# A change to a kernel

A Trainium2 kernel in Tile. Each change is traced through the code before it is run; then its result is given, and at the end why.

## The inputs

From the reference program:

~~~python
D_MODEL = 2048
BATCH = 1
SEQ = 256
DEPTH = 4
CHUNK = 64
Q_BLOCK = 128
N_MIXERS = 3
N_A = (DEPTH + 2) // 3
N_B = (DEPTH + 1) // 3
N_C = DEPTH // 3
PLE_DIM = 256
ROPE_THETA = 10000.0
EPS = 1e-6
DA_HEAD_DIM = 128
DA_V_DIM = 2 * DA_HEAD_DIM
DA_HEADS = D_MODEL // DA_V_DIM
DA_WIDTH = DA_HEADS * DA_V_DIM
MLA_NOPE = 128
MLA_ROPE = 64
MLA_V = 128
MLA_HEADS = D_MODEL // MLA_V
MLA_Q_RANK = 512
MLA_KV_RANK = 512
MLA_WIDTH = MLA_HEADS * MLA_V
LRU_WIDTH = D_MODEL
LRU_BLOCKS = 8
LRU_BLOCK = LRU_WIDTH // LRU_BLOCKS
CONV_WIDTH = 4
LRU_C = 8.0
kernel_name = "hybrid_diffattn_mla_rglru_streaming"
F32 = jnp.float32
~~~

The reference program's inputs, by name, type and shape:

~~~text
x: float32 [1, 256, 2048]
p: float32 [4, 1, 256, 256]
positions: int32 [1, 256]
norm_gain: float32 [4, 2048]
a_w_in: float32 [2, 2048, 8192]
a_q_norm: float32 [2, 128]
a_k_norm: float32 [2, 128]
a_lambda_q1: float32 [2, 128]
a_lambda_k1: float32 [2, 128]
a_lambda_q2: float32 [2, 128]
a_lambda_k2: float32 [2, 128]
a_sub_norm: float32 [2, 256]
a_w_out: float32 [2, 2048, 2048]
b_w_in: float32 [1, 2048, 3136]
b_cq_norm: float32 [1, 512]
b_ckv_norm: float32 [1, 512]
b_w_uq: float32 [1, 512, 3072]
b_w_ukv: float32 [1, 512, 4096]
b_q_nope_norm: float32 [1, 128]
b_q_rope_norm: float32 [1, 64]
b_k_nope_norm: float32 [1, 128]
b_k_rope_norm: float32 [1, 64]
b_w_out: float32 [1, 2048, 2048]
c_w_in: float32 [1, 2048, 4096]
c_conv_w: float32 [1, 4, 2048]
c_conv_b: float32 [1, 2048]
c_w_a: float32 [1, 8, 256, 256]
c_b_a: float32 [1, 2048]
c_w_x: float32 [1, 8, 256, 256]
c_b_x: float32 [1, 2048]
c_lambda: float32 [1, 2048]
c_w_out: float32 [1, 2048, 2048]
ple_norm: float32 [4, 2048]
ple_w_gate: float32 [4, 2048, 2048]
ple_w_proj: float32 [4, 256, 2048]
~~~

## The kernel

This version passes the check below. Parts that the changes do not touch are left out, as marked.

~~~python
import math
from contextlib import ExitStack
import concourse.bass as bass
import concourse.tile as tile
from concourse import mybir
from concourse._compat import with_exitstack
from concourse.masks import make_identity
F32 = mybir.dt.float32
F32R = mybir.dt.float32r
I32 = mybir.dt.int32
AF = mybir.ActivationFunctionType
ALU = mybir.AluOpType
AX = mybir.AxisListType
PSUM = bass.MemoryType.PSUM
D = 2048
NT = 256
DEPTH = 4
KT = D // 128
EPS = 1e-6
NEG = -1e30
MAGIC = 12582912.0
V_NORM = 0
V_PLE = V_NORM + 64
V_CONVW = V_PLE + 64
V_CONVB = V_CONVW + 64
V_BA = V_CONVB + 16
V_BX = V_BA + 16
V_LAM = V_BX + 16
V_CQ = V_LAM + 16
V_CKV = V_CQ + 4
V_QN = V_CKV + 4
V_KN = V_QN + 1
V_INV = V_KN + 1
V_POS = V_INV + 64
V_N = V_POS + 2
def two_pi_parts():
    parts = []
    e = 96
    rest = 497805226624462170461043889244
    for _ in range(5):
        top = rest.bit_length() - 12
        m = rest >> top
        parts.append(float(m) * 2.0 ** (top - e))
        rest -= m << top
    return parts
class Build:
    VERBOSE = False
    RAW = 4
    def __init__(self, ctx, tc, A, out):
        self.tc, self.nc, self.A, self.out = tc, tc.nc, A, out
        pool = lambda name, bufs=1, **kw: ctx.enter_context(tc.tile_pool(name=name, bufs=bufs, **kw))
# ... lines 52 to 54 left out
        self.wk = pool("work")
# ... lines 56 to 58 left out
        self.X = [self.cp.tile([128, KT, 512], F32R, name=f"X{i}") for i in range(2)]
        self.units = []
# ... lines 61 to 71 left out
    def unit(self, src, n, run, need=((), ())):
        self.units.append([src, n, run, need])
    def weave(self, u, n):
        self.woven[u] = n
    def order(self):
        u = 0
        while u < len(self.units):
            n = self.woven.get(u, 1)
            self.seq += [(v, i) for i in range(2) for v in range(u, u + n)]
            u += n
    def dma(self, i, cuts=1, between=None):
        if i < len(self.seq):
            u, j = self.seq[i]
            src, n = self.units[u][0:2]
            h = n // 2
            r = self.raw_p.tile([128, 1024], F32, tag="raw", name="raw")
            for o in range(0, h, h // cuts):
                a = j * h + o
                self.nc.sync.dma_start(out=r[:, o:o + h // cuts], in_=src[:, a:a + h // cuts])
                if between is not None and o == 0:
                    between()
            self.raws[i] = r
    def half(self, i):
        return self.units[self.seq[i][0]][1] // 2
    def prep_hi(self, i, cuts=1):
        if i < len(self.seq):
            h = self.half(i)
            wh = self.w_p.tile([128, 1024], F32R, tag="wh", name="wh")
            for o in range(0, h, h // cuts):
                s = slice(o, o + h // cuts)
                self.nc.scalar.activation(out=wh[:, s], in_=self.raws[i][:, s], func=AF.Copy)
            self.preps[i] = [wh]
    def prep_lo(self, i, cuts=1, between=None):
        if i < len(self.seq):
            h = self.half(i)
            wl = self.w_p.tile([128, 1024], F32R, tag="wl", name="wl")
# ... lines 108 to 117 left out
    def kview(w, n):
        return lambda k: w[:, k * n:(k + 1) * n]
    def spawn(self, gen):
        self.side.append(gen)
    def set(self, name):
        self.flags[name] = self.it
    def ready(self, name):
        return self.flags.get(name, 1 << 30) < self.it
# ... lines 126 to 144 left out
    def run_gens(gens):
        for g in list(gens):
            try:
                next(g)
            except StopIteration:
                gens.remove(g)
# ... lines 151 to 166 left out
    def post(self, fn, need=None):
        self.posts.append((need, fn()))
    def mm(self, out, lhsT, rhs, start, stop):
        self.nc.tensor.matmul(out=out, lhsT=lhsT, rhs=rhs, start=start, stop=stop)
    def bank(self):
        return self.ps_m.tile([128, 512], F32, tag="mm", name="mm")
    def sbank(self):
        return self.ps_s.tile([128, 512], F32, tag="sd", name="sd")
    def small(self, n, tag):
        return self.sm.tile([128, n], F32, tag=tag, name=tag)
    def a_half(self, ps, i, wh, wl, X):
        h, l = self.kview(wh, 128), self.kview(wl, 128)
        for k in range(8):
            x = X[:, 8 * i + k, :]
            if i == 1 and k == 7:
                self.mm(ps[:, 0:256], l(k), x[:, 0:256], False, False)
                self.mm(ps[:, 0:512], h(k), x, False, True)
            else:
                self.mm(ps[:, 0:512], h(k), x, i == 0 and k == 0, False)
                self.mm(ps[:, 0:256], l(k), x[:, 0:256], False, False)
    def a_half_flat(self, ps, i, wh, wl, X):
        h, l = self.kview(wh, 128), self.kview(wl, 128)
        for k in range(8):
            x = X[:, 8 * i + k, :]
            self.mm(ps[:, 0:256], h(k), x[:, 256:512], i == 0 and k == 0, False)
            self.mm(ps[:, 0:256], l(k), x[:, 0:256], False, False)
            self.mm(ps[:, 0:256], h(k), x[:, 0:256], False, i == 1 and k == 7)
    def a_unit(self, src, X, done, need=((), ()), first=None, flat=False):
        st = {}
        def run(i, wh, wl):
            if i == 0:
                if first is not None:
                    first()
                st["ps"] = self.bank()
            (self.a_half_flat if flat else self.a_half)(st["ps"], i, wh, wl, X)
            if i == 1:
                done(st["ps"])
        self.unit(src, 2048, run, need)
    def b_half(self, ps, wh, wl, X, k0, first, last):
        h, l = self.kview(wh, 512), self.kview(wl, 512)
        for k in range(2):
            for tt in range(2):
                xh = X[:, k0 + k, tt * 128:tt * 128 + 128]
                xl = X[:, k0 + k, 256 + tt * 128:256 + tt * 128 + 128]
                self.mm(ps[tt], xl, h(k), first and k == 0, False)
                self.mm(ps[tt], xh, h(k), False, False)
                self.mm(ps[tt], xh, l(k), False, last and k == 1)
    def split(self, X, k, src, gain=None, n=1, e=None):
        nc = self.nc
        if n == 1 and len(src.shape) == 2:
            hi, lo = X[:, k, 0:256], X[:, k, 256:512]
        else:
            hi, lo = X[:, k:k + n, 0:256], X[:, k:k + n, 256:512]
        if gain is None:
            nc.scalar.activation(out=hi, in_=src, func=AF.Copy)
            nc.vector.tensor_tensor(out=lo, in0=src, in1=hi.bitcast(F32), op=ALU.subtract)
        else:
            if e is None:
                nc.scalar.activation(out=hi, in_=src, func=AF.Copy, scale=gain)
            else:
                e.tensor_scalar(out=hi, in0=src, scalar1=gain, scalar2=None, op0=ALU.mult)
            nc.vector.scalar_tensor_tensor(
                out=lo, in0=src, scalar=gain, in1=hi.bitcast(F32), op0=ALU.mult, op1=ALU.subtract)
    def rsqrt(self, y, v):
        self.nc.gpsimd.tensor_tensor(out=y, in0=v, in1=self.nhalf[:, 0:v.shape[1]], op=ALU.pow)
    def acc_sq(self, acc, src, first, e=None):
        nc = self.nc
        if first:
            nc.scalar.activation(out=acc, in_=src, func=AF.Square)
        else:
            t = self.wk.tile([128, 256], F32, tag="sq", name="sq", bufs=2)
            nc.scalar.activation(out=t, in_=src, func=AF.Square)
            (e or nc.gpsimd).tensor_tensor(out=acc, in0=acc, in1=t, op=ALU.add)
    def token_rstd(self, acc, n, key):
        nc = self.nc
        ps = self.sbank()
        for tt in range(2):
            self.mm(ps[:, tt:tt + 1], acc[:, tt * 128:tt * 128 + 128], self.ones[:, 0:1], True, True)
        v, y = (self.small(2, s) for s in ("ncv", "ncy" + key))
        nc.vector.tensor_scalar(out=v, in0=ps[:, 0:2], scalar1=1.0 / n, scalar2=EPS, op0=ALU.mult, op1=ALU.add)
        self.rsqrt(y, v)
        return y
    def norm_rows(self, acc, n, flag):
        nc = self.nc
        y = self.token_rstd(acc, n, "r")
        r = self.wk.tile([128, 256], F32, tag="rstdB", name="rstdB", bufs=2)
        for tt in range(2):
# ... lines 254 to 256 left out
        ps = self.sbank()
# ... lines 258 to 261 left out
    def norm_cols(self, acc, n, key, flag):
        y = self.token_rstd(acc, n, key)
        y2 = self.small(2, "nc2" + key)
        self.nc.gpsimd.tensor_tensor(out=y2, in0=y, in1=y, op=ALU.mult)
        setattr(self, "rs_" + key, (y, y2))
        self.flags[flag] = self.it - 1
        return
        yield
    def setup(self):
        nc, A = self.nc, self.A
        cp = self.cp
        self.hT = cp.tile([128, KT, NT], F32, name="hT")
        self.vec = cp.tile([128, V_N], F32, name="vec")
        self.ident = cp.tile([128, 128], F32, name="ident")
        self.ones = cp.tile([128, 128], F32, name="ones")
        self.cos = cp.tile([128, 2, 64], F32, name="cos")
        self.sin = cp.tile([128, 2, 64], F32, name="sin")
        self.pos_i = self.vec[:, V_POS:V_POS + 2].bitcast(I32)
        self.inv = self.vec[:, V_INV:V_INV + 64]
        self.CS = cp.tile([128, 4, 2, 128], F32, name="CS")
        self.nhalf = cp.tile([128, 16], F32, name="nhalf")
# ... lines 283 to 312 left out
    def warm(self, n):
        ps = self.sbank()
        for _ in range(n):
            self.mm(ps[:, 0:128], self.ones, self.ones, True, True)
    def first_split(self, a, b, e=None):
        for k in range(a, b):
            self.split(self.X[0], k, self.hT[:, k, :], self.vec[:, k:k + 1], e=e)
            self.set(("x", 0, k))
    def first_rest(self):
        for a in (6, 10, 14):
            self.first_split(a, min(a + 4, KT))
            yield
    def load_xt(self):
        i = len(self.xt)
        t = self.wk.tile([128, 1024], F32, tag="ABDD"[i], name="xt", bufs=(1, 1, 2, 2)[i])
        self.nc.sync.dma_start(out=t, in_=self.A["xt"][i])
        self.xt.append(t)
# ... lines 330 to 351 left out
        self.rs_h = (y, y2)
        self.set("rs0")
    def new_acc(self):
        return self.wk.tile([128, 256], F32, tag="acc", name="acc", bufs=2)
    def load_da_rows(self, j):
        self.rows = self.wk.tile([128, 1024], F32, tag="C", name="rows")
        self.nc.sync.dma_start(out=self.rows, in_=self.A["da_rows"][j:j + 1, :].to_broadcast([128, 1024]))
    def trig(self):
        nc = self.nc
        v = nc.vector
        tr = self.wk.tile([128, 5, 128], F32, tag="G", name="trig", bufs=2)
# ... lines 363 to 367 left out
        for tt in range(2):
# ... lines 369 to 392 left out
    def rope_tables(self, idx, gain, half):
        v = self.nc.gpsimd
        st = 64 // half
        C = self.CS[:, 2 * idx, :, 0:2 * half]
        S = self.CS[:, 2 * idx + 1, :, 0:2 * half]
# ... lines 398 to 406 left out
    def rope(self, o, src, idx, tt, nb, half, tmp):
        v = self.nc.vector
        d = 2 * half
        C = self.CS[:, 2 * idx, tt, 0:d].unsqueeze(1).to_broadcast([128, nb, d])
        S = self.CS[:, 2 * idx + 1, tt, 0:d]
        s1 = S[:, 0:half].unsqueeze(1).to_broadcast([128, nb, half])
        s2 = S[:, half:d].unsqueeze(1).to_broadcast([128, nb, half])
        v.tensor_tensor(out=tmp[:, :, 0:half], in0=src[:, :, half:d], in1=s1, op=ALU.mult)
        v.tensor_tensor(out=tmp[:, :, half:d], in0=src[:, :, 0:half], in1=s2, op=ALU.mult)
        v.tensor_tensor(out=o, in0=src, in1=C, op=ALU.mult)
        v.tensor_tensor(out=o, in0=o, in1=tmp, op=ALU.add)
    def da_consts(self, j, layer):
# ... lines 419 to 426 left out
        t = self.wk.tile([128, 2, 128], F32, tag="sq", name="lamt", bufs=2)
# ... lines 428 to 434 left out
        self.sub = self.wk.tile([128, 256], F32, tag="sub", name="sub")
        v.tensor_scalar(out=self.sub, in0=r[:, 768:1024], scalar1=1.0 - lam_init, scalar2=None, op0=ALU.mult)
        self.set(f"dac{layer}")
    def da_layer(self, j, layer, X, Y):
        W = self.A["a_w_in"]
        st = {}
        for hp in range(4):
            for part in "qkvg":
                for c in range(4):
                    g = (hp * 4 + "qkvg".index(part)) * 4 + c
                    def run(i, wh, wl, hp=hp, part=part, c=c):
                        if c == 0 and i == 0:
                            st["ps"] = [self.bank(), self.bank()]
                            if hp == 0 and part == "q":
                                self.spawn(self.da_consts(j, layer))
                        self.b_half(st["ps"], wh, wl, X, 4 * c + 2 * i, c == 0 and i == 0, c == 3 and i == 1)
                        if c == 3 and i == 1:
                            ps = st["ps"]
                            if part == "q":
                                self.keys += 1
                                self.hpst = {"key": self.keys}
                                self.spawn(self.da_attn(layer, hp, self.hpst, Y))
                            f = {"q": self.da_qk, "k": self.da_qk, "v": self.da_v, "g": self.da_g}[part]
                            self.spawn(f(layer, part, self.hpst, ps))
                    need = [[("x", layer, 4 * c + 2 * i + 1)] for i in range(2)] if hp == 0 and part == "q" else ((), ())
                    self.unit(W[j * 64 + g], 2048, run, need)
    def sumsq(self, ps, nb, d, out):
        nc = self.nc
        for tt in range(2):
            t = self.wk.tile([128, nb * d], F32, tag="r0", name="sqt", bufs=2)
            nc.scalar.activation(out=t, in_=ps[tt][:, 0:nb * d], func=AF.Square)
            nc.vector.tensor_reduce(out=out[:, tt * nb:tt * nb + nb], in_=t.rearrange("p (b d) -> p b d", d=d),
                                    axis=AX.X, op=ALU.add)
    def block_inv(self, ss, nb, d, rs, name, mul2=1.0):
        p = self.nc.gpsimd
        rs1, rs2 = (r.unsqueeze(2).to_broadcast([128, 2, nb]) for r in rs)
        w, y = (self.small(2 * nb, s) for s in ("biv", name))
        blocks = lambda x: x.rearrange("p (t b) -> p t b", t=2)
        p.tensor_tensor(out=blocks(w), in0=blocks(ss), in1=rs2, op=ALU.mult)
        p.tensor_scalar(out=w, in0=w, scalar1=1.0 / (d * mul2), scalar2=EPS / mul2, op0=ALU.mult, op1=ALU.add)
        self.rsqrt(y, w)
        p.tensor_tensor(out=blocks(y), in0=blocks(y), in1=rs1, op=ALU.mult)
        return y
    def transposes(self, dst, srcs, scale=None):
        nc = self.nc
        nb = dst.shape[1]
        for b0 in range(0, nb, 2):
# ... lines 482 to 487 left out
            src = ps.rearrange("p (b t) -> p b t", b=2)
            if scale is None:
                nc.scalar.activation(out=o, in_=src, func=AF.Copy)
            else:
                nc.scalar.activation(out=o, in_=src, func=AF.Copy, scale=scale)
    def da_qk(self, layer, part, st, ps):
        nc = self.nc
# ... lines 495 to 498 left out
        idx = 0 if part == "q" else 1
        inv = self.block_inv(ss, 4, 128, self.rs_h, "inv" + part, 2.0 ** -7 if part == "q" else 1.0)
        st["inv" + part] = inv
        rot = self.wk.tile([128, 2, 4, 128], F32, tag="G", name="rot", bufs=2)
        o = [rot[:, 0], rot[:, 1]]
        for tt in range(2):
            tmp = self.wk.tile([128, 4, 128], F32, tag="r3", name="rtmp")
# ... lines 506 to 508 left out
        if part == "k":
            for tt in range(2):
                nc.gpsimd.tensor_tensor(out=o[tt], in0=o[tt], op=ALU.mult,
                                        in1=inv[:, tt * 4:tt * 4 + 4].unsqueeze(2).to_broadcast([128, 4, 128]))
        yield
        yield
        T = self.wk.tile([128, 4, 256], F32, tag="A" if part == "q" else "B", name=part + "T")
        self.transposes(T, [x.rearrange("p b d -> p (b d)") for x in o])
        st[part + "T"] = T
        self.flags[st["key"], part] = self.it
    def da_v(self, layer, part, st, ps):
        V = self.wk.tile([128, 2, 512], F32, tag="C", name="V")
        for tt in range(2):
            self.nc.scalar.activation(out=V[:, tt, :], in_=ps[tt], func=AF.Copy, scale=self.rs_h[0][:, tt:tt + 1])
        st["V"] = V
        self.flags[st["key"], "v"] = self.it
        return
        yield
    def da_g(self, layer, part, st, ps):
        g = self.wk.tile([128, 2, 512], F32, tag="D", name="sg", bufs=2)
        for tt in range(2):
            self.nc.scalar.activation(out=g[:, tt, :], in_=ps[tt], func=AF.Silu, scale=self.rs_h[0][:, tt:tt + 1])
        for tt in range(2):
            x = g[:, tt, :].rearrange("p (h e) -> p h e", h=2)
            self.nc.vector.tensor_tensor(out=x, in0=x, in1=self.sub.unsqueeze(1).to_broadcast([128, 2, 256]),
                                         op=ALU.mult)
        st["g"] = g
        self.flags[st["key"], "g"] = self.it
        return
        yield
    def softmax_part(self, ps, E, nk, blocks, s, nb, scale=None, scales=None):
        nc, v = self.nc, self.nc.vector
        n = len(blocks)
        P = ps[:, 0:n * nk].rearrange("p (b k) -> p b k", k=nk)
        v.memset(P[0:64, :, nk - 64:nk], NEG)
# ... lines 544 to 546 left out
        if scales is None:
            v.tensor_scalar(out=nb_, in0=mx, scalar1=-scale, scalar2=None, op0=ALU.mult)
        else:
            v.scalar_tensor_tensor(out=nb_, in0=mx, scalar=-1.0, in1=scales, op0=ALU.mult, op1=ALU.mult)
        for i, b in enumerate(blocks):
            nc.scalar.activation(out=E[:, b, 0:nk], in_=P[:, i, :], func=AF.Exp, bias=nb_[:, i:i + 1],
                                 scale=scale if scales is None else scales[:, i:i + 1], accum_out=s[:, b:b + 1])
    def da_attn(self, layer, hp, st, Y):
        nc, v = self.nc, self.nc.vector
# ... lines 556 to 560 left out
        E0 = self.wk.tile([128, 4, 128], F32, tag="E0", name="E0")
        E1 = self.wk.tile([128, 4, 256], F32, tag="E1", name="E1")
        ps = self.sbank()
        for b in range(4):
            self.mm(ps[:, b * 128:b * 128 + 128], qT[:, b, 0:128], kT[:, b, 0:128], True, True)
        self.softmax_part(ps, E0, 128, range(4), s[:, 0:4], 0, scales=inv[:, 0:4])
        yield
        for b0 in (0, 2):
            ps = self.sbank()
            for b in (0, 1):
                self.mm(ps[:, b * 256:b * 256 + 256], qT[:, b0 + b, 128:256], kT[:, b0 + b, :], True, True)
            self.softmax_part(ps, E1, 256, (b0, b0 + 1), s[:, 4:8], 0, scales=inv[:, 4 + b0:6 + b0])
            yield
        rec = self.small(8, "srec")
        v.reciprocal(out=rec, in_=s)
        cc = self.small(4, "cc")
        sv = s.rearrange("p (a c) -> p a c", c=2)
        rv = rec.rearrange("p (a c) -> p a c", c=2)
        v.scalar_tensor_tensor(out=cc, in0=sv[:, :, 0], scalar=self.nlam, in1=rv[:, :, 1], op0=ALU.mult, op1=ALU.mult)
        for j in range(2):
            for tt, E in ((0, E0), (1, E1)):
                v.scalar_tensor_tensor(out=E[:, 2 * j, :], in0=E[:, 2 * j + 1, :], scalar=cc[:, 2 * tt + j:2 * tt + j + 1],
                                       in1=E[:, 2 * j, :], op0=ALU.mult, op1=ALU.add)
        yield
        WT = self.wk.tile([128, 2, 384], F32, tag="P", name="WT")
        for j in range(2):
            ps = self.sbank()
            nc.tensor.transpose(ps[:, 0:128], E0[:, 2 * j, :], self.ident)
            nc.tensor.transpose(ps[:, 128:256], E1[:, 2 * j, 0:128], self.ident)
            nc.tensor.transpose(ps[:, 256:384], E1[:, 2 * j, 128:256], self.ident)
            nc.scalar.activation(out=WT[:, j, :], in_=ps[:, 0:384], func=AF.Copy)
        yield
        while not self.ready((key, "v")):
            yield
        V = st["V"]
        o = [self.sbank(), self.sbank()]
        so = self.small(4, "so")
        for j in range(2):
            e = slice(j * 256, j * 256 + 256)
            self.mm(o[0][:, e], WT[:, j, 0:128], V[:, 0, e], True, True)
        for j in range(2):
            e = slice(j * 256, j * 256 + 256)
            self.mm(o[1][:, e], WT[:, j, 128:256], V[:, 0, e], True, False)
            self.mm(o[1][:, e], WT[:, j, 256:384], V[:, 1, e], False, True)
        for tt in range(2):
            for j in range(2):
                t = self.wk.tile([128, 256], F32, tag="sq", name="osq", bufs=2)
                nc.scalar.activation(out=t, in_=o[tt][:, j * 256:j * 256 + 256], func=AF.Square,
                                     accum_out=so[:, 2 * tt + j:2 * tt + j + 1])
        w, y = (self.small(4, n) for n in ("ow", "oy"))
        r0 = rv[:, :, 0]
        g_ = nc.gpsimd
        g_.tensor_tensor(out=w, in0=so, in1=r0, op=ALU.mult)
        g_.tensor_tensor(out=w, in0=w, in1=r0, op=ALU.mult)
        g_.tensor_scalar(out=w, in0=w, scalar1=1.0 / 256, scalar2=EPS, op0=ALU.mult, op1=ALU.add)
        self.rsqrt(y, w)
        g_.tensor_tensor(out=y, in0=y, in1=r0, op=ALU.mult)
        yield
        while not self.ready((key, "g")):
            yield
        g = st["g"]
        for tt in range(2):
            for j in range(2):
                e = slice(j * 256, j * 256 + 256)
                v.scalar_tensor_tensor(out=g[:, tt, e], in0=o[tt][:, e], scalar=y[:, 2 * tt + j:2 * tt + j + 1],
                                       in1=g[:, tt, e], op0=ALU.mult, op1=ALU.mult)
        yield
        for f0 in (0, 2):
            ps = self.sbank()
            for f in range(2):
                for tt in range(2):
                    nc.tensor.transpose(ps[:, f * 256 + tt * 128:f * 256 + tt * 128 + 128],
                                        g[:, tt, (f0 + f) * 128:(f0 + f + 1) * 128], self.ident)
            self.split(Y, 4 * hp + f0, ps.rearrange("p (f t) -> p f t", f=2), n=2)
        self.set(("y", layer, hp))
    def mla_layer(self, layer, X, Y):
        A = self.A
        nc, v = self.nc, self.nc.vector
        XC = Y[:, 8:16, :]
        ms = {}
        def a_unit(src, fn, flag, need=((), ()), first=None):
            self.a_unit(src, X, lambda ps: self.post(lambda: fn(ps), flag), need, first)
        def lat(m):
            def fn(ps):
                c = self.fold(ps, "cl")
                v.tensor_tensor(out=c, in0=c, in1=self.rstdB, op=ALU.mult)
                yield
                if m < 8:
                    col = V_CQ + m
                    self.split(XC, m, c, self.vec[:, col:col + 1])
                    self.set(("xc", m))
                    key = "q" if m < 4 else "kv"
                    if m % 4 == 0:
                        ms["acc" + key] = self.new_acc()
                    self.acc_sq(ms["acc" + key], c, m % 4 == 0)
                    if m % 4 == 3:
                        self.pre.append(self.norm_cols(ms["acc" + key], 512, "c" + key, "rsc" + key))
                else:
                    self.spawn(self.mla_kpe(c))
            return fn
        def gate(m):
            def fn(ps):
                if m % 4 == 0:
                    ms["sg"] = self.wk.tile([128, 4, 256], F32, tag="D", name="sgT", bufs=2)
                    ms["sgs", m // 4] = ms["sg"]
                c = self.fold(ps, "cl")
                v.tensor_tensor(out=c, in0=c, in1=self.rstdB, op=ALU.mult)
                sg = ms["sg"]
                yield
                nc.scalar.activation(out=sg[:, m % 4, :], in_=c, func=AF.Silu)
                if m % 4 == 3:
                    self.set(("sg", m // 4))
# ... lines 673 to 677 left out
        def proj(src, k0, fn):
            st = {}
            def run(i, wh, wl):
                if i == 0:
                    st["ps"] = [self.bank(), self.bank()]
                self.b_half(st["ps"], wh, wl, XC, k0 + 2 * i, i == 0, i == 1)
                if i == 1:
                    self.spawn(fn(st["ps"]))
            self.unit(src, 2048, run, [[("xc", k0 + 3)], ()])
        def hg(i):
            def start(ps):
                self.spawn(self.mla_attn(i, ms, Y))
                return self.mla_nope(ps, i, "q", ms)
            proj(A["b_uq"][[0, 2, 3, 5][i]], 0, start)
            if i % 2 == 0:
                proj(A["b_uq"][[1, 0, 4][i]], 0, lambda ps: self.mla_pe(ps, i, ms))
            proj(A["b_ukv"][2 * i], 4, lambda ps: self.mla_nope(ps, i, "k", ms))
            proj(A["b_ukv"][2 * i + 1], 4, lambda ps: self.mla_v(ps, i, ms))
        def gates(r):
            for m in r:
                a_unit(A["b_gate"][m], gate(m), f"rs{layer}")
# ... lines 699 to 707 left out
    def fold(self, ps, tag):
        c = self.wk.tile([128, 256], F32, tag=tag, name=tag, bufs=2)
        self.nc.scalar.activation(out=c, in_=ps[:, 256:512], func=AF.Copy)
        self.nc.vector.tensor_tensor(out=c, in0=ps[:, 0:256], in1=c, op=ALU.add)
        return c
    def mla_consts(self):
        nc, v = self.nc, self.nc.vector
        self.qkg = self.small(1, "qkg")
        v.tensor_tensor(out=self.qkg, in0=self.vec[:, V_QN:V_QN + 1], in1=self.vec[:, V_KN:V_KN + 1], op=ALU.mult)
        r = self.wk.tile([128, 128], F32, tag="sub", name="mrows")
        nc.gpsimd.dma_start(out=r, in_=self.A["mla_rows"].to_broadcast([128, 128]))
        yield
        yield
        self.rope_tables(0, r[:, 0:64], 32)
        self.rope_tables(1, r[:, 64:128], 32)
        self.set("mlac")
    def mla_kpe(self, c):
        nc, v = self.nc, self.nc.vector
        yield
        ps = self.sbank()
        for tt in range(2):
            nc.tensor.transpose(ps[:, tt * 128:tt * 128 + 128], c[:, tt * 128:tt * 128 + 128], self.ident)
        src = ps[:, 0:256].rearrange("p (t d) -> p t d", t=2)[:, :, 0:64]
        kp3 = self.wk.tile([128, 3, 2, 64], F32, tag="E0", name="kp3")
# ... lines 732 to 738 left out
        z = self.wk.tile([128, 2, 2, 128], F32, tag="r3", name="kpz")
# ... lines 740 to 742 left out
        for tt in range(2):
# ... lines 744 to 750 left out
        ps = self.sbank()
# ... lines 752 to 755 left out
        self.kpeT = self.wk.tile([128, 2, NT], F32, tag="xp", name="kpeT")
        nc.scalar.activation(out=self.kpeT.rearrange("p e t -> p (e t)"), in_=ps, func=AF.Copy)
        self.set("kpe")
    def mla_nope(self, ps, i, part, ms):
# ... lines 760 to 767 left out
        x = self.wk.tile([128, 2, 512], F32, tag="G", name="nope", bufs=2)
        for tt in range(2):
            nc.scalar.activation(out=x[:, tt, :], in_=ps[tt], func=AF.Copy)
        yield
        for tt in range(2):
# ... lines 773 to 776 left out
        T = self.wk.tile([128, 4, 256], F32, tag="A" if part == "q" else "B", name=part + "nT")
# ... lines 778 to 780 left out
    def mla_pe(self, ps, i, ms):
# ... lines 782 to 787 left out
        rot = self.wk.tile([128, 2, 8, 64], F32, tag="G", name="prot", bufs=2)
        o = [rot[:, 0], rot[:, 1]]
        for tt in range(2):
            nc.scalar.activation(out=o[tt], in_=ps[tt].rearrange("p (b d) -> p b d", d=64), func=AF.Copy)
        for tt in range(2):
            yield
            tmp = self.wk.tile([128, 8, 64], F32, tag="r3", name="ptmp")
# ... lines 795 to 798 left out
        T = self.wk.tile([128, 4, 256], F32, tag="H", name="peT")
# ... lines 800 to 803 left out
    def mla_v(self, ps, i, ms):
        while not self.ready("rsckv"):
            yield
        V = self.wk.tile([128, 2, 512], F32, tag="C", name="mV")
        for tt in range(2):
            self.nc.scalar.activation(out=V[:, tt, :], in_=ps[tt], func=AF.Copy, scale=self.rs_ckv[0][:, tt:tt + 1])
        ms["v", i] = V
        self.set(("v", i))
    def mla_attn(self, i, ms, Y):
        nc, v = self.nc, self.nc.vector
        scale = 192.0 ** -0.5
# ... lines 815 to 819 left out
        E0 = self.wk.tile([128, 4, 128], F32, tag="E0", name="mE0")
        E1 = self.wk.tile([128, 4, 256], F32, tag="E1", name="mE1")
        def scores1(h0):
            ps = self.sbank()
            for h in (h0, h0 + 1):
                o = ps[:, (h - h0) * 256:(h - h0) * 256 + 256]
                self.mm(o, qT[:, h, 128:256], kT[:, h, :], True, False)
                self.mm(o, pT[:, ph + h // 2, 128:256], kp[:, h % 2, :], False, True)
            self.softmax_part(ps, E1, 256, (h0, h0 + 1), s[:, 4:8], 0, scale=scale)
        rec = self.small(8, "srec")
        def normalise(h0):
            for tt, E in ((0, E0), (1, E1)):
                c = slice(tt * 4 + h0, tt * 4 + h0 + 2)
                v.reciprocal(out=rec[:, c], in_=s[:, c])
                for h in (h0, h0 + 1):
                    v.tensor_scalar(out=E[:, h, :], in0=E[:, h, :], scalar1=rec[:, tt * 4 + h:tt * 4 + h + 1],
                                    scalar2=None, op0=ALU.mult)
        PT = self.wk.tile([128, 4, 384], F32, tag="P", name="PT")
        def transpose_p(h0):
            for h in (h0, h0 + 1):
                ps = self.sbank()
                nc.tensor.transpose(ps[:, 0:128], E0[:, h, :], self.ident)
                nc.tensor.transpose(ps[:, 128:256], E1[:, h, 0:128], self.ident)
                nc.tensor.transpose(ps[:, 256:384], E1[:, h, 128:256], self.ident)
                nc.scalar.activation(out=PT[:, h, :], in_=ps[:, 0:384], func=AF.Copy)
        ps = self.sbank()
# ... lines 846 to 862 left out
        V, sg = ms["v", i], ms["sgs", i]
# ... lines 864 to 874 left out
    def lru_layer(self, layer, X, Y, tags):
        A = self.A
        nc, v = self.nc, self.nc.vector
        ls = {}
        def a_unit(src, fn, need=((), ()), first=None):
            self.a_unit(src, X, lambda ps: self.post(lambda: fn(ps), f"rs{layer}"), need, first)
        def xb(m):
            def fn(ps):
                i = m % 4
                if i == 0:
                    ls["xc"] = self.wk.tile([128, 4, 256], F32, tag="A" if (m // 4) % 2 else "B", name="xc")
                    ls["XC"] = [self.wk.tile([128, 2, 512], F32R, tag=t, name="XC") for t in "HP"]
                if m % 2 == 0:
                    ls["xp"] = self.wk.tile([128, 2, 260], F32, tag="xp", name="xp")
                xp = ls["xp"][:, m % 2, :]
                t = self.wk.tile([128, 256], F32, tag="cl", name="xt", bufs=2)
                v.memset(xp[:, 0:3], 0.0)
                nc.scalar.activation(out=t, in_=ps[:, 256:512], func=AF.Copy)
                v.tensor_tensor(out=t, in0=ps[:, 0:256], in1=t, op=ALU.add)
                v.tensor_tensor(out=xp[:, 3:259], in0=t, in1=self.rstdB, op=ALU.mult)
                xc, XC = ls["xc"][:, i, :], ls["XC"]
                yield
                cw = V_CONVW + 4 * m
                nc.scalar.activation(out=xc, in_=xp[:, 3:259], func=AF.Identity, scale=self.vec[:, cw + 3:cw + 4],
                                     bias=self.vec[:, V_CONVB + m:V_CONVB + m + 1])
                for jj in (2, 1, 0):
                    v.scalar_tensor_tensor(out=xc, in0=xp[:, jj:jj + 256], scalar=self.vec[:, cw + jj:cw + jj + 1],
                                           in1=xc, op0=ALU.mult, op1=ALU.add)
                yield
                self.split(XC[i // 2], i % 2, xc)
                self.set(("XC", m))
            return fn
        def gate(m):
            def fn(ps):
                if m % 4 == 0:
                    ls["z", m // 4] = self.wk.tile([128, 4, 256], F32, tag="C" if m < 12 else "G", name="z",
                                                       bufs=1 if m < 12 else 2)
                c = self.fold(ps, "cl")
                v.tensor_tensor(out=ls["z", m // 4][:, m % 4, :], in0=c, in1=self.rstdB, op=ALU.mult)
                self.set(("z", m))
                return
                yield
            return fn
        def ax(P):
            banks = {}
            def run(g, wh, wl):
                h, l = (x.rearrange("p (a k n) -> p a k n", a=2, k=2) for x in (wh, wl))
                XC = ls["XC"]
                for a in range(2):
                    ps = banks[g, a] = self.sbank()
                    for jt in range(2):
                        o = ps[:, jt * 256:jt * 256 + 256]
                        c = slice(jt * 128, jt * 128 + 128)
                        for k in range(2):
                            X2 = XC[g][:, k, :]
                            self.mm(o, h[:, a, k, c], X2[:, 0:256], k == 0, False)
                            self.mm(o, h[:, a, k, c], X2[:, 256:512], False, False)
                            self.mm(o, l[:, a, k, c], X2[:, 0:256], False, k == 1)
                if g == 0:
                    return
                xc = ls["xc"]
                def fn():
                    ri = [self.wk.tile([128, 4, 256], F32, tag="E1" if a == 0 else "D", name="ri", bufs=1 if a == 0 else 2) for a in range(2)]
                    for (g, a), ps in sorted(banks.items(), key=lambda b: b[0][1]):
                        if (g, a) == (0, 1):
                            yield
                        for jt in range(2):
                            m = 4 * P + 2 * g + jt
                            col = (V_BA if a == 0 else V_BX) + m
                            nc.scalar.activation(out=ri[a][:, 2 * g + jt, :], in_=ps[:, jt * 256:jt * 256 + 256],
                                                 func=AF.Sigmoid, bias=self.vec[:, col:col + 1])
                    self.spawn(self.lru_scan(P, ri[0], ri[1], xc, ls, Y))
                self.post(fn)
            self.unit(A["c_ax"][P], 2048, run, [[("XC", 4 * P + 3)], ()])
        self.weave(len(self.units), 3)
        for P in range(4):
            n0 = (0, 0, 0, 0)[P]
            n1 = (2, 2, 2, 2)[P]
            for m in range(4 * P, 4 * P + n0):
                a_unit(A["c_gate"][m], gate(m))
            for m in range(4 * P, 4 * P + 4):
                need = [[("x", layer, 7)], [("x", layer, 15)]] if m < 3 else ((), ())
                a_unit(A["c_xb"][m], xb(m), need, (lambda: self.spawn(self.lru_consts())) if m == 0 else None)
            for m in range(4 * P + n0, 4 * P + n1):
                a_unit(A["c_gate"][m], gate(m))
# ... lines 960 to 965 left out
    def lru_consts(self):
# ... lines 967 to 971 left out
        nc.vector.tensor_tensor(out=z, in0=n, in1=lam, op=ALU.max)
        nc.scalar.activation(out=z, in_=z, func=AF.Exp, scale=-1.0)
        v.tensor_scalar(out=t, in0=z, scalar1=2.0, scalar2=None, op0=ALU.add)
        nc.vector.reciprocal(out=t, in_=t)
# ... lines 976 to 988 left out
    def lru_scan(self, P, r, ig, xc, ls, Y):
        nc, v = self.nc, self.nc.vector
        a = self.wk.tile([128, 4, 256], F32, tag="G", name="a", bufs=2)
        for i in range(4):
            m = 4 * P + i
            nc.scalar.activation(out=a[:, i, :], in_=r[:, i, :], func=AF.Exp, scale=self.c8n[:, m:m + 1])
        for i in range(4):
            m = 4 * P + i
            nc.scalar.activation(out=r[:, i, :], in_=r[:, i, :], func=AF.Tanh, scale=self.c8p[:, m:m + 1])
        nc.gpsimd.tensor_tensor(out=ig, in0=ig, in1=xc, op=ALU.mult)
        b = xc
        v.tensor_tensor(out=b, in0=a, in1=a, op=ALU.mult)
        yield
        v.scalar_tensor_tensor(out=b, in0=b, scalar=1.0, in1=r, op0=ALU.add, op1=ALU.mult)
        nc.scalar.activation(out=b, in_=b, func=AF.Sqrt)
        yield
        v.tensor_tensor(out=b, in0=b, in1=ig, op=ALU.mult)
        for i in range(4):
            v.tensor_tensor_scan(out=r[:, i, :], data0=a[:, i, :], data1=b[:, i, :], initial=0.0,
                                 op0=ALU.mult, op1=ALU.add)
        z = None
        for a, b in ((0, 4),) if P < 3 else ((0, 3), (3, 4)):
            while not self.ready(("z", 4 * P + b - 1)):
                yield
            z = ls["z", P][:, a:b, :]
            nc.scalar.activation(out=z, in_=z, func=AF.Silu)
            if P < 3:
                yield
            v.tensor_tensor(out=z, in0=z, in1=r[:, a:b, :], op=ALU.mult)
            if P < 3 or a == 0:
                yield
            self.split(Y, 4 * P + a, z, n=b - a)
        self.set(("y", 2, P))
    def ple_proj(self, layer, i, tag, bufs):
        nc = self.nc
        held = []
        def run(j, h, l):
            held.append((h, l))
            if j == 0:
                return
            (wh, wl) = zip(*held)
            if i == 0:
                self.pw = [None] * 4
            banks = []
            for b in range(2):
                ps = self.bank()
                banks.append(ps)
                for e in range(2):
                    o = ps[:, e * 256:e * 256 + 256]
                    c = slice((2 * b + e) * 128, (2 * b + e + 1) * 128)
                    for k in range(2):
                        self.mm(o, wh[k][:, c], self.XP[:, k, 0:256], k == 0, False)
                        self.mm(o, wh[k][:, c], self.XP[:, k, 256:512], False, False)
                        self.mm(o, wl[k][:, c], self.XP[:, k, 0:256], False, k == 1)
            def fn():
                pw = self.pw[i] = self.wk.tile([128, 4, 256], F32, tag=tag, name="pw", bufs=bufs)
                for b in range(2):
                    nc.scalar.activation(out=pw[:, 2 * b:2 * b + 2, :].rearrange("p a t -> p (a t)"),
                                         in_=banks[b], func=AF.Copy)
                self.set(("pw", layer, i))
                return
                yield
            self.post(fn)
        self.unit(self.A["ple_w_proj"][4 * layer + i], 1024, run, [(), [("xp", layer)]])
    def load_p(self, layer, tag, bufs, wait):
        pr = self.wk.tile([128, 2, 256], F32, tag="r3", name="praw")
        self.nc.sync.dma_start(out=pr, in_=self.A["p"][layer])
        for _ in range(wait):
            yield
        self.XP = self.wk.tile([128, 2, 512], F32R, tag=tag, name="XP", bufs=bufs)
        for k in range(2):
            self.split(self.XP, k, pr[:, k, :])
        self.set(("xp", layer))
    def out_proj(self, layer, W, Y, X, mid):
        nc, v = self.nc, self.nc.vector
        st = {}
        if layer % 3 == 2:
            self.weave(len(self.units), 3)
        for m in range(KT):
            def done(ps, m=m):
                def fn():
                    if m == 0:
                        st["acc"] = self.new_acc()
                    hk = self.hT[:, m, :]
                    v.tensor_tensor(out=hk, in0=ps[:, 0:256], in1=hk, op=ALU.add)
                    v.tensor_tensor(out=hk, in0=ps[:, 256:512], in1=hk, op=ALU.add)
                    yield
                    col = V_PLE + 16 * layer + m
                    self.split(X, m, hk, self.vec[:, col:col + 1])
                    self.acc_sq(st["acc"], hk, m == 0)
                    self.set(("h", layer, m))
                    if m == KT - 1:
                        self.pre.append(self.norm_rows(st["acc"], D, f"ple{layer}"))
                self.post(fn)
            self.a_unit(W[m], Y, done, [[("y", layer, i) for i in r] for r in ((0, 1), (2, 3))])
            if m in mid:
                self.ple_proj(layer, *mid[m])
    def ple(self, layer, X, Xn):
        nc, v = self.nc, self.nc.vector
        st = {}
        self.weave(len(self.units), 3)
        for m in range(KT):
            flat = layer == DEPTH - 1 and m == KT - 1
            def done(ps, m=m, flat=flat):
                def fn():
                    if m == 0:
                        st["acc"] = self.new_acc()
                    hk = self.hT[:, m, :]
                    last = m == KT - 1
                    if flat:
                        c = self.wk.tile([128, 256], F32, tag="cl", name="cl", bufs=2)
                        v.tensor_tensor(out=c, in0=ps[:, 0:256], in1=self.rstdB, op=ALU.mult)
                    else:
                        c = self.fold(ps, "cl")
                        v.tensor_tensor(out=c, in0=c, in1=self.rstdB, op=ALU.mult)
                    if not last:
                        yield
                    nc.scalar.activation(out=c, in_=c, func=AF.Sigmoid)
                    p = v if last else nc.gpsimd
                    p.tensor_tensor(out=c, in0=c, in1=self.pw[m // 4][:, m % 4, :], op=ALU.mult)
                    p.tensor_tensor(out=hk, in0=hk, in1=c, op=ALU.add)
                    if not last:
                        yield
                    if layer == DEPTH - 1:
                        nc.sync.dma_start(out=self.out[:, m, :], in_=hk)
                        return
                    if m < KT - 2:
                        yield
                    col = V_NORM + 16 * (layer + 1) + m
                    self.split(Xn, m, hk, self.vec[:, col:col + 1])
                    self.set(("x", layer + 1, m))
                    self.acc_sq(st["acc"], hk, m == 0, v if last else None)
                    if last:
                        if (layer + 1) % 3 == 0:
                            self.pre.append(self.norm_cols(st["acc"], D, "h", f"rs{layer + 1}"))
                        else:
                            self.pre.append(self.norm_rows(st["acc"], D, f"rs{layer + 1}"))
                self.post(fn, f"ple{layer}")
            need = [[("h", layer, 7)], [("h", layer, 15), ("pw", layer, 3)]] if m < 3 else ((), ())
            self.a_unit(self.A["ple_w_gate"][layer * KT + m], X, done, need, flat=flat)
    def at_first(self, u0, fn):
        run0 = self.units[u0][2]
        def run(i, wh, wl):
            if i == 0:
                fn()
            run0(i, wh, wl)
        self.units[u0][2] = run
    def build(self):
        A = self.A
        x, y = self.X
        nA = 0
        for layer in range(DEPTH):
            u0 = len(self.units)
            kind = layer % 3
            tags = {0: [("A", 1), ("B", 1), ("G", 2), ("G", 2)], 1: [("A", 1), ("B", 1), ("G", 2), ("E1", 1)],
                    2: [("B", 1), ("C", 1), ("D", 2), ("A", 1)]}[kind]
            if kind == 0:
                self.da_layer(nA, layer, x, y)
                W = A["a_w_out"][nA * KT:(nA + 1) * KT]
                if layer > 0:
                    self.at_first(u0, lambda nA=nA: self.load_da_rows(nA))
                nA += 1
            elif kind == 1:
                self.mla_layer(layer, x, y)
                W = A["b_w_out"]
            else:
                self.lru_layer(layer, x, y, tags)
                W = A["c_w_out"]
            u1 = len(self.units) - (4, 4, 6)[kind]
            xp = (("H", 1, 2), ("G", 2, 2), ("H", 1, 1))[kind]
            if kind < 2:
                for i in range(4):
                    self.ple_proj(layer, i, *tags[i])
            self.out_proj(layer, W, y, x, {3: (3, *tags[3])} if kind == 2 else {})
            self.at_first(u1, lambda layer=layer, xp=xp: self.spawn(self.load_p(layer, *xp)))
            self.ple(layer, x, y)
            x, y = y, x
        self.order()
        with self.tc.manual_schedule():
# ... lines 1168 to 1171 left out
def trunk_kernel(ctx: ExitStack, tc: tile.TileContext, A, out):
    Build(ctx, tc, A, out).build()
def _stat(w):
    import numpy as np
    k, m = w.shape
    return np.ascontiguousarray(w.reshape(k // 128, 128, m // 128, 128).transpose(2, 1, 0, 3)).reshape(m // 128, 128, k)
def _mov(w):
    import numpy as np
    k, m = w.shape
    return np.ascontiguousarray(
        w.reshape(k // 512, 4, 128, m // 512, 512).transpose(3, 0, 2, 1, 4)).reshape(m // 512, k // 512, 128, 2048)
def _cols(v):
    import numpy as np
    return np.ascontiguousarray(v.reshape(-1, 128).T)
# ... lines 1186 to 1233 left out
def kernel(**inputs):
# ... lines 1235 to 1239 left out
    A = {n: nc.dram_tensor(f"in_{n}", v.shape, mybir.dt.from_np(v.dtype), kind="ExternalInput").ap()
         for n, v in arrays.items()}
    out = nc.dram_tensor("out_0", (128, KT, NT), F32, kind="ExternalOutput").ap()
# ... lines 1243 to 1248 left out
~~~

## The check

Each version is built for the chip and then run in the instruction-level simulator with its race detector on. The run must end, and the outputs must be finite and agree with the reference within bounds. A version can fail by a data race, a semaphore race, a deadlock, NaN or inf, wrong values, a read of memory that it has not written, or a refusal by the build. The simulator fills memory that was never written with NaN and refuses most reads of bytes that still belong to an earlier tile. Tile gives a tile its slot at its first write; tiles of one tag take their slots in the order in which the code first writes them, while other ready work may be reordered; a deadlock over slots is found when the kernel is built.

## Change 1, to the kernel above

~~~diff
--- before.py
+++ after.py
@@ -517,9 +517,12 @@
         st[part + "T"] = T
         self.flags[st["key"], part] = self.it
     def da_v(self, layer, part, st, ps):
-        V = self.wk.tile([128, 2, 512], F32, tag="C", name="V")
-        for tt in range(2):
-            self.nc.scalar.activation(out=V[:, tt, :], in_=ps[tt], func=AF.Copy, scale=self.rs_h[0][:, tt:tt + 1])
+        V = [self.wk.tile([128, 2, 512], F32R, tag=t, name="V") for t in "CH"]
+        for tt in range(2):
+            r = self.rs_h[0][:, tt:tt + 1]
+            self.nc.scalar.activation(out=V[0][:, tt, :], in_=ps[tt], func=AF.Copy, scale=r)
+            self.nc.vector.scalar_tensor_tensor(out=V[1][:, tt, :], in0=ps[tt], scalar=r, in1=V[0][:, tt, :].bitcast(F32),
+                                                op0=ALU.mult, op1=ALU.subtract)
         st["V"] = V
         self.flags[st["key"], "v"] = self.it
         return
@@ -582,26 +585,28 @@
                 v.scalar_tensor_tensor(out=E[:, 2 * j, :], in0=E[:, 2 * j + 1, :], scalar=cc[:, 2 * tt + j:2 * tt + j + 1],
                                        in1=E[:, 2 * j, :], op0=ALU.mult, op1=ALU.add)
         yield
-        WT = self.wk.tile([128, 2, 384], F32, tag="P", name="WT")
+        WT = self.wk.tile([128, 2, 2, 384], F32R, tag="P", name="WT")
         for j in range(2):
             ps = self.sbank()
             nc.tensor.transpose(ps[:, 0:128], E0[:, 2 * j, :], self.ident)
             nc.tensor.transpose(ps[:, 128:256], E1[:, 2 * j, 0:128], self.ident)
             nc.tensor.transpose(ps[:, 256:384], E1[:, 2 * j, 128:256], self.ident)
-            nc.scalar.activation(out=WT[:, j, :], in_=ps[:, 0:384], func=AF.Copy)
+            nc.scalar.activation(out=WT[:, j, 0, :], in_=ps[:, 0:384], func=AF.Copy)
+            v.tensor_tensor(out=WT[:, j, 1, :], in0=ps[:, 0:384], in1=WT[:, j, 0, :].bitcast(F32), op=ALU.subtract)
         yield
         while not self.ready((key, "v")):
             yield
         V = st["V"]
         o = [self.sbank(), self.sbank()]
         so = self.small(4, "so")
-        for j in range(2):
-            e = slice(j * 256, j * 256 + 256)
-            self.mm(o[0][:, e], WT[:, j, 0:128], V[:, 0, e], True, True)
-        for j in range(2):
-            e = slice(j * 256, j * 256 + 256)
-            self.mm(o[1][:, e], WT[:, j, 128:256], V[:, 0, e], True, False)
-            self.mm(o[1][:, e], WT[:, j, 256:384], V[:, 1, e], False, True)
+        for tt, ks in ((0, (0,)), (1, (0, 1))):
+            for j in range(2):
+                e = slice(j * 256, j * 256 + 256)
+                for k in ks:
+                    q = slice((tt + k) * 128, (tt + k + 1) * 128)
+                    self.mm(o[tt][:, e], WT[:, j, 0, q], V[1][:, k, e], k == 0, False)
+                    self.mm(o[tt][:, e], WT[:, j, 1, q], V[0][:, k, e], False, False)
+                    self.mm(o[tt][:, e], WT[:, j, 0, q], V[0][:, k, e], False, k == ks[-1])
         for tt in range(2):
             for j in range(2):
                 t = self.wk.tile([128, 256], F32, tag="sq", name="osq", bufs=2)
@@ -943,7 +948,11 @@
                             col = (V_BA if a == 0 else V_BX) + m
                             nc.scalar.activation(out=ri[a][:, 2 * g + jt, :], in_=ps[:, jt * 256:jt * 256 + 256],
                                                  func=AF.Sigmoid, bias=self.vec[:, col:col + 1])
-                    self.spawn(self.lru_scan(P, ri[0], ri[1], xc, ls, Y))
+                    scan = self.lru_scan(P, ri[0], ri[1], xc, ls, Y)
+                    if P < 3:
+                        self.spawn(scan)
+                    else:
+                        yield from scan
                 self.post(fn)
             self.unit(A["c_ax"][P], 2048, run, [[("XC", 4 * P + 3)], ()])
         self.weave(len(self.units), 3)
@@ -1037,9 +1046,9 @@
                     o = ps[:, e * 256:e * 256 + 256]
                     c = slice((2 * b + e) * 128, (2 * b + e + 1) * 128)
                     for k in range(2):
-                        self.mm(o, wh[k][:, c], self.XP[:, k, 0:256], k == 0, False)
-                        self.mm(o, wh[k][:, c], self.XP[:, k, 256:512], False, False)
-                        self.mm(o, wl[k][:, c], self.XP[:, k, 0:256], False, k == 1)
+                        self.mm(o, wh[k][:, c], self.XP[k][:, 0:256], k == 0, False)
+                        self.mm(o, wh[k][:, c], self.XP[k][:, 256:512], False, False)
+                        self.mm(o, wl[k][:, c], self.XP[k][:, 0:256], False, k == 1)
             def fn():
                 pw = self.pw[i] = self.wk.tile([128, 4, 256], F32, tag=tag, name="pw", bufs=bufs)
                 for b in range(2):
@@ -1055,9 +1064,15 @@
         self.nc.sync.dma_start(out=pr, in_=self.A["p"][layer])
         for _ in range(wait):
             yield
-        self.XP = self.wk.tile([128, 2, 512], F32R, tag=tag, name="XP", bufs=bufs)
+        if tag == "r0":
+            XP = [self.wk.tile([128, 1, 512], F32R, tag=tag, name="XP", bufs=bufs) for _ in range(2)]
+            XP = [x[:, 0, :] for x in XP]
+        else:
+            XP = self.wk.tile([128, 2, 512], F32R, tag=tag, name="XP", bufs=bufs)
+            XP = [XP[:, k, :] for k in range(2)]
+        self.XP = XP
         for k in range(2):
-            self.split(self.XP, k, pr[:, k, :])
+            self.split(XP[k].unsqueeze(1), 0, pr[:, k, :])
         self.set(("xp", layer))
     def out_proj(self, layer, W, Y, X, mid):
         nc, v = self.nc, self.nc.vector
@@ -1146,7 +1161,7 @@
                 self.da_layer(nA, layer, x, y)
                 W = A["a_w_out"][nA * KT:(nA + 1) * KT]
                 if layer > 0:
-                    self.at_first(u0, lambda nA=nA: self.load_da_rows(nA))
+                    self.at_first(u0 - 4, lambda nA=nA: self.load_da_rows(nA))
                 nA += 1
             elif kind == 1:
                 self.mla_layer(layer, x, y)
@@ -1154,8 +1169,8 @@
             else:
                 self.lru_layer(layer, x, y, tags)
                 W = A["c_w_out"]
-            u1 = len(self.units) - (4, 4, 6)[kind]
-            xp = (("H", 1, 2), ("G", 2, 2), ("H", 1, 1))[kind]
+            u1 = len(self.units) - (4, 4, 10)[kind]
+            xp = (("D", 2, 2), ("G", 2, 2), ("r0", 2, 2))[kind]
             if kind < 2:
                 for i in range(4):
                     self.ple_proj(layer, i, *tags[i])
~~~

### Trace

**Step 1. The diff, hunk by hunk.**
- `da_v`: V becomes two F32R tiles [128,2,512], tags C and H. ACT writes the high part and DVE the residual.
- `da_attn`: WT becomes [128,2,2,384] F32R on tag P, with ACT writing plane 0 and DVE plane 1. The value matmuls become three products per key tile, into `o[0]` and `o[1]`.
- `ax`: for P = 3 the scan runs inside the post by `yield from` instead of being spawned.
- `ple_proj`: XP is indexed as a list of two [128,512] views.
- `load_p`: tag r0 gives two [128,1,512] tiles; other tags give one tile seen as two views.
- `build`: the `da_rows` load moves to unit `u0 - 4`.
- `build`: kind 2 starts `load_p` 10 units before the end. XP tags become D (2 bufs), G (2), r0 (2).

**Step 2. Do the new tiles enlarge any tag?**
V[1] is 2·512·4 = 4096 bytes on H, whose other tiles `peT` and lru `XC` are 4·256·4 = 4096. WT is 2·2·384·4 = 6144 on P, and `PT` is 4·384·4 = 6144 there. XP on D is 4096, like `sg`. Each XP tile on r0 is 2048, like `sqt` with nb·d = 512. The bufs agree: D 2, r0 2, C, H and P one. No printed tag grows.

**Step 3. `da_v` operands and order.**
The new DVE instruction reads `ps[tt]` (PSUM), the pointer scalar `r` (SBUF) and `V[0]` (SBUF). Is it legal? The Trainium skill allows a VectorE instruction at most one tensor input from PSUM, and pointer scalars do not count, so it is. The output is SBUF.

Can ACT and DVE meet in one bank? DVE for tt = 0 reads what ACT wrote from that bank, so it waits for ACT. ACT then goes on with `ps[1]`, another bank. The residual is `ps*r - hi`, the form `split` uses. No collision is left.

**Step 4. V lifetimes on C and H.**
V of hp+1 is written 16 units, 32 halves, after V of hp. `da_attn` reads `st["V"]` after `self.ready((key, "v"))`, in the block that follows its WT transposes. Are these reads emitted before the next V write? The generator has a handful of yields after its keys are ready, well under 32. The H tile has the lifetime of the C tile, whose rotation existed before. Other printed users of H are `peT` (layer 1) and lru `XC` (layer 2), the latter finished when ax(3) has run. XP no longer takes H in layers 0, 2 and 3, so nothing contends.

**Step 5. WT.**
`WT[:, j, 0, :]` is written by ACT from `ps[:, 0:384]`; DVE then subtracts it from the same PSUM region. One input is PSUM, and the DVE read follows ACT's result. Both planes fill all 384 columns for j = 0 and 1, so no byte the matmuls read is unwritten. E0, E1 and `ident` stay F32, hence the transposes are unchanged.

**Step 6. The value matmuls.**
tt = 0, k = 0: q = 0:128 with V tile 0. tt = 1, k = 0: q = 128:256 with V tile 0; k = 1: q = 256:384 with V tile 1. These match the old slices.

Flags for tt = 1, j = 0: start at `V[1][:,0,e]`, then five accumulating, stop at the last hi·hi. For j = 1 start comes again in the same bank. Does it damage j = 0? The Trainium skill says `first_mm` clears bits over the bank but not data; group j = 0 is complete by then, since matmuls run in program order. The products hi·lo, lo·hi and hi·hi give the full value less lo·lo. Both operands are F32R each time. The values hold.

**Step 7. `yield from scan` for P = 3.**
`fn` was already a generator. The scan waits for `("z", 14)` and `("z", 15)`, which gate posts set. Could it block them by sitting in the post list? `step` is left out. Posts such as the `ple` one yield three times, four advances, while a unit gives two halves, so one-at-a-time handling would fall steadily behind. `run_gens` advances every generator of a list once per call. The printed lines therefore point to concurrent posts, though they do not prove it. The risk remains as residual.

Names: `xc`, `ls`, `ri` are the same objects. Tag G: `a` of P = 3 needs the slot of `a` of P = 2, last read by the P = 2 scans. The P = 3 `ri[0]` on E1 already needed `r` of P = 2 to be read out by its last multiply, which comes later than those scans. The earlier start of the scan therefore asks for nothing new.

**Step 8. XP indexing.**
For r0: `x[:, 0, :]` is [128,512]; `XP[k].unsqueeze(1)` is [128,1,512]; `split` with k = 0 and a 2-D source takes `X[:, 0, 0:256]` and `X[:, 0, 256:512]`. The matmuls read those columns of the same views. In the other branch the comprehension still sees the tile, as the name is rebound only afterwards. `self.XP` is assigned after the yields and before `set(("xp", layer))`, on which the unit's second half waits. The matmuls all run there, as j = 0 returns early. Shapes and names agree.

**Step 9. XP on D in layers 0 and 3.**
`u1` is computed before the projections are appended, so it is the first g unit of hp = 3. Order on D: sg0, sg1, sg2, XP, sg3. XP takes sg1's slot. sg3 must wait for sg2 (XP is still needed). Is sg2's last read emitted by then? sg2 was written at the end of hp 2; its attention needs only a few more steps, and sg3 comes 32 halves later. XP is freed after the four projections; layer 1's `sgT` is later. No cycle forms.

**Step 10. XP on r0 in layer 2.**
Two tiles fill both slots until `ple_proj` i = 3, at out_proj m = 3. Printed r0 users are `sumsq` only; its next use is layer 3, after the whole `ple` phase. `lru_consts` is partly left out, but it is spawned at m = 0 of the layer. Starting at −10 only makes `xp` ready sooner; `praw` on r3 has no printed layer-2 rival.

**Step 11. Rows at `u0 - 4`.**
That is `ple` of layer 2, m = 12. The rows need slot C, held by `pw[1]`, read for m = 4..7. Unit 7 finishes at half 15 and its post reads `pw[1]` one advance later; unit 12 begins at half 24. The z tiles on C are older, and z of P = 3 is on G. `ple2` should be ready early, since `need` and the weave exist to cover it. `da_consts` still starts in layer 3's first unit and reads `self.rows`; V takes C after that, as before. The DMA waits only on work already emitted.

**Step 12. Weighing.**
No fault was reached. The riskiest new access is the `da_rows` DMA over `pw[1]`, closed by the 9-half gap between unit 7's end and unit 12's start. Next is the P = 3 scan inside a post, supported by `run_gens` advancing every generator. The H tile is closed by its lifetime equal to C's. The forecast is a pass, with a deadlock as the main alternative.

Verdict before the run: it passes the check (chance of passing: 84 in 100).

### Result

The version passed the check. It also gave the right result on a Trainium2 chip.

## Why change 1 passed

A near version deadlocked:

~~~text
DeadlockException: Deadlock detected!
Tile raw_3290 (needed by I-3291, InstDMACopy from kernel.py::90) is waiting for a slot of tag 'raw' (without tag= or offset=, a tile's tag is its name) of pool 'raw' (bufs=4); all of that tag's slots are held by raw_3195, raw_3225, raw_3241, raw_3271.
Tile XP_3283 (needed by I-3284, InstActivation from kernel.py::221) is waiting for a slot of tag 'H' of pool 'work' (bufs=1); all of that tag's slots are held by V_3138.
If the tiles on a line above must be live at the same time, raise bufs= for their tag or give some of them another tag.
  line 1258, in kernel: with tile.TileContext(nc) as tc:
~~~

From that version to this one:

~~~diff
--- before.py
+++ after.py
@@ -1171,5 +1171,5 @@
                 W = A["c_w_out"]
             u1 = len(self.units) - (4, 4, 10)[kind]
-            xp = (("H", 1, 2), ("G", 2, 2), ("r0", 2, 2))[kind]
+            xp = (("D", 2, 2), ("G", 2, 2), ("r0", 2, 2))[kind]
             if kind < 2:
                 for i in range(4):
~~~

The place most likely to break is the new residual tile `V[1]` on tag "H", which has one slot. In layers 0 and 3 `u1 = len(self.units) - (4, 4, 10)[kind]` is the first g unit of hp = 3. `load_p` is spawned there, just after `V` of hp = 3 was written, and writes `XP` after two yields. The value matmuls of `da_attn` that read `V[1]` come later in the emitted order, after the score, softmax and transpose steps.

The near version gives "H" for kind 0. Its message names exactly that pair: `XP_3283`, needed by I-3284, an InstActivation, waits for 'H', held by `V_3138`. Likely, that activation blocks the scalar stream. The `WT` copies and weight preparation behind it then cannot run, the raw buffers are not freed, and `raw_3290` waits too.

`("D", 2, 2)` removes the cycle. In tag order `XP` follows the `sg` tiles of hp 0 to 2 and takes the slot of hp 1, long read out. `sg` of hp 3 takes the slot of hp 2. `XP` is read by the four `ple_proj` units. The deciding rule, that a tile takes its slot at its first write and must wait while the tag is full, comes from the stated check and the message.

The trace in hindsight. The forecast was right. Steps 4 and 9 decided it: step 4 notes that `XP` no longer takes H, and step 9 gives the D order, `XP` in the slot of `sg1`, with 32 halves between `sg2` and `sg3`. Step 12 ranks the `da_rows` load and the P = 3 scan first and closes H by "its lifetime equal to C's"; that alone would not have saved the near version, where `XP` shared H.

Step 7 rested on the left-out `step`, and step 10 on partly left-out `lru_consts`. The pass settles that neither the scan inside the post nor the `r0` tiles deadlock. The chip run gave the right result as well.

To carry over. When a tile that lives across several generator steps is put on a single-slot tag, list the other tiles of that tag and check that none is first written, on an in-order engine, before the last reader of the long-lived tile has been emitted.
